# A change to a kernel

A Trainium2 kernel in raw Bass. Each change is traced through the code before it is run; then its result is given, and at the end why.

## The inputs

From the reference program:

~~~python
D_MODEL = 1024
BATCH = 1
SEQ = 512
DEPTH = 1
HEAD_DIM = 64
N_SB = 4
N_MOBA = 4
N_FOX = 4
N_DSA = 4
BRANCH_W = 4 * HEAD_DIM
N_BRANCH = 4
Q_BLOCK = 128
MOBA_BLOCK = 256
MOBA_TOPK = 3
MOBA_Q_CHUNK = 32
DSA_TOPK = 256
IDX_HEADS = 8
IDX_DIM = 32
T5_BUCKETS = 32
T5_MAX_DIST = 128
D_FF = 2816
CONV_W = 3
RMS_EPS = 1e-6
NEG_BIG = -1e30
IN_SIZES = (
    [BRANCH_W] * 3
    + [BRANCH_W] * 3
    + [BRANCH_W] * 3 + [N_FOX]
    + [BRANCH_W, HEAD_DIM, HEAD_DIM]
    + [IDX_HEADS * IDX_DIM, IDX_DIM, IDX_HEADS]
)
P_IN = int(sum(IN_SIZES))
IN_SPLITS = tuple(int(v) for v in np.cumsum(IN_SIZES)[:-1])
DEPTH_2 = 2
MIX_WIDTH = D_MODEL
N_GROUPS = 4
GROUP_WIDTH = MIX_WIDTH // N_GROUPS
EPS = 1e-6
ROPE_THETA = 10000.0
MLA_HEADS = 4
MLA_NOPE = 64
MLA_ROPE = 32
MLA_V = GROUP_WIDTH // MLA_HEADS
MLA_Q_LORA = 256
MLA_KV_LORA = 128
ATTN_BLOCK = 128
SG_HEADS = 4
SG_CHUNK = 128
SG_HALF = GROUP_WIDTH
HG_HEADS = 4
HG_KEY = 128
HG_VAL = GROUP_WIDTH // HG_HEADS
RET_QK = 64
def setup_inputs(seed=0):
    out = dict(first_inputs(seed))
    for name, value in second_inputs(seed + 1).items():
        if name != "x":
            out[name + "_2"] = value
    return out
def setup_inputs(seed=0):
    import zlib
    import numpy as np
    out = dict(_drawn_inputs(seed))
    spreads = {}
    factors = {}
    for name, (base, spread) in spreads.items():
        noise = np.random.default_rng([zlib.crc32(name.encode()), seed]).standard_normal(out[name].shape)
        drawn = base * np.exp(spread * noise) if base else spread * noise
        out[name] = __import__('jax').numpy.asarray(drawn.astype(out[name].dtype))
    for name, factor in factors.items():
        out[name] = (out[name] * factor).astype(out[name].dtype)
    return out
~~~

## The kernel

This version passes the check below. Parts that the changes do not touch are left out, as marked.

~~~python
import itertools
from contextlib import ExitStack
import numpy as np
import concourse.bass as bass
from concourse import mybir
F32 = mybir.dt.float32
F32R = mybir.dt.float32r
BF16 = mybir.dt.bfloat16
U8 = mybir.dt.uint8
I32 = mybir.dt.int32
ACT = mybir.ActivationFunctionType
ALU = mybir.AluOpType
AX = mybir.AxisListType
P = 128
S = 512
TT = S // P
D = 1024
DC = D // P
# ... lines 19 to 22 left out
LAYERS = 2
EPS = 1e-6
# ... lines 25 to 28 left out
PIECE = 1024
ARENA = 26920
OPERANDS = 18432
MLA_D = 96
# ... lines 33 to 48 left out
A_ROWS = dict(mix=0, ffn=8, fin1=16, fin2=24, conv_b=32)
A_NROWS = 32 + 2 * FC
# ... lines 51 to 69 left out
    what = BEHIND.get(unit - 1)
# ... lines 71 to 75 left out
def constants():
# ... lines 77 to 91 left out
    cols = np.zeros((P, 4))
# ... lines 93 to 127 left out
    key = [np.exp((P - 1 - p).astype(f32) * g) for g in lg]
# ... lines 129 to 148 left out
    def up(self, *what):
        self.n += self.unit
        if what:
            self.same(*what)
        return self.sem, self.unit
    def same(self, *what):
        assert what not in self.book.marks, what
        self.book.marks[what] = (self.name, self.n)
class Engine(Count):
    def at(self, *what):
        known = self.book.known
        if known is None:
            return self.sem, 1
        name, n = known.marks[what]
        return self.book.sems[name], n
    def last(self):
        return self.sem, self.n
def program(nc, x, out, k, scratch, book):
# ... lines 167 to 172 left out
    pcol = sb("pcol", [P, A_NROWS // 4 * 4])
# ... lines 174 to 188 left out
    eps = sb("eps", [P, 1])
# ... lines 190 to 193 left out
    wh, wl = sb("wh", [P, 2, PIECE], F32R), sb("wl", [P, 2, PIECE], F32R)
    lcol = sb("lcol", [P, LAYERS * L_NROWS])
    ones = sb("ones", [P, 3, P])
    nrm = sb("nrm", [P, 3, S])
# ... lines 198 to 201 left out
    def area(n, at=None):
# ... lines 203 to 240 left out
    bias = area(4096).rearrange("p (h u) -> p h u", h=8)
# ... lines 242 to 245 left out
    def operand(at, n=DC):
# ... lines 247 to 256 left out
    sq, total = chunks(area(1024, OPERANDS)), chunks(area(1024))
# ... lines 258 to 270 left out
    outrow = area(4096, 8192).rearrange("p (i d) -> p i d", i=TT)
    sg4 = chunks(area(2048), 4)
    scaled = chunks(area(2048), 4)
# ... lines 274 to 322 left out
    bank = [ctx.enter_context(nc.psum_tensor(f"bank{i}", [P, S], F32)) for i in range(8)]
    SC, PT, OB = bank[4:6], bank[6], bank[7]
# ... lines 325 to 331 left out
    T = Engine(book, book.sems["tensor_done"], "tensor_done")
    V = Engine(book, book.sems["vector_done"], "vector_done")
    A = Engine(book, book.sems["scalar_done"], "scalar_done")
# ... lines 335 to 337 left out
    rounded_read = book.sems["rounded_read"]
# ... lines 339 to 346 left out
    pair_of = {}
# ... lines 348 to 351 left out
    ident = C("ident")
    @block.sync
    def _(sp):
# ... lines 355 to 447 left out
        up = k["w_up"][0]
# ... lines 449 to 510 left out
    def _(pool):
# ... lines 512 to 525 left out
    def _(pe):
        slabs = {}
        turn = [0]
        def slab_start(key, wide=False, ring=2, by_banks=False):
# ... lines 530 to 538 left out
        def second_bank(key):
            before = out_of[key]
            if before and before[0] in BY_BANKS:
                pe.wait_ge(*T.at("evac", *before))
        def piece_split(part):
            pe.wait_ge(split, 2 * used_at.n + part)
        def piece_used(ins, *what):
            ins.then_inc(*used.up(*what))
            used_at.up()
        def products(psum, cols, rhs, wait=True, middle=None, whole=True):
# ... lines 549 to 563 left out
        def piece_cols(c0=0, width=P, n=P):
            p = used_at.n % 2
            return lambda w, i: w[:, p, i * width + c0:i * width + c0 + n]
        def gemm_fm(key, rhs, ready=None, order=range(DC), wide=False, late=DC):
# ... lines 568 to 573 left out
        def fm_steps(key, rhs, ready, order, wide, late):
# ... lines 575 to 581 left out
            for at, end, b in steps:
# ... lines 583 to 586 left out
                for i in order[at:end]:
                    xhi, xlo = rhs[i]
# ... lines 589 to 605 left out
        def gemm_half(key, rhs, b, wide=False, middle=None):
            s = slab_start(key, wide, 2, True) if b == 0 else pair_of[key]
            if b:
                second_bank(key)
            ins = products(bank[2 * s + b][:, :], piece_cols(), rhs, middle=middle)
            piece_used(ins, *(("gemm", *key) if b else ("gemm0", *key)))
        def token_major(s, rhs, cols, both_parts=None, middle=None, pieces=2, key=None):
# ... lines 613 to 633 left out
        def gemm_tm(key, rhs, middle=None):
# ... lines 635 to 643 left out
        def parts(a, b, n):
            return [(a[:, i, :], b[:, i, :]) for i in range(n)]
        now = [0]
        def grains_fm(key, rhs, ring=2):
            s = slab_start(key, False, ring, True)
            last = len(rhs) - 1
            for b in range(2):
                o, cols = bank[2 * s + b][:, :], piece_cols()
# ... lines 652 to 667 left out
        def grains_tm(key, rhs, ring=2):
# ... lines 669 to 698 left out
        xk, yk, mk = parts(xh, xl, DC), parts(yh, yl, DC), parts(mh, ml, DC)
        def squares(tag, psum, n=0):
# ... lines 701 to 743 left out
        def attentions(runs, between, start):
            n = NH * TT
            def scores(v):
                tag, queries, keys, mask, _ = runs[v // n]
# ... lines 748 to 760 left out
            for v in range(len(runs) * n):
                tag, _, _, _, value = runs[v // n]
# ... lines 763 to 819 left out
        def second_slab(key):
            s = slab_start(key)
            cols = piece_cols()
# ... lines 823 to 860 left out
        def behind(names, key, u, middle=None):
# ... lines 862 to 897 left out
        def gate_or_branch(what, b, g=0, n=0, middle=None):
# ... lines 899 to 913 left out
        def branch(key, rhs2, wide=False, middle=None):
# ... lines 915 to 920 left out
        def branches(key, j, rhs2):
            banks = []
            piece_split(1)
            for c in range(4):
# ... lines 925 to 930 left out
                psum, cols = banks[c], piece_cols(c * P, 512)
# ... lines 932 to 936 left out
            for c, psum in enumerate(banks):
                cols = piece_cols(c * P, 512)
# ... lines 939 to 980 left out
        for what in LAST:
# ... lines 982 to 987 left out
        def ffn(tag, rhs, after, far, between=lambda q, kk: None):
# ... lines 989 to 995 left out
            for q in range(4):
                s = slab_start((tag, "d", q), True)
                for kk in range(FC // 2):
# ... lines 999 to 1002 left out
                    def cols(w, i, b):
                        a = g % 2 * 512 + i * 256 + b * P
                        return w[:, p, a:a + P]
                    def first(b):
                        for i in range(2):
                            xhi, xlo = hid[2 * kk + i]
# ... lines 1009 to 1043 left out
        for l in range(LAYERS):
# ... lines 1045 to 1090 left out
            def latent_keys():
# ... lines 1092 to 1095 left out
                ins.then_inc(*T.up("gemm", "uk", l))
# ... lines 1097 to 1197 left out
            def mean_square(tag, c, psum, src):
                pe.wait_ge(*T.at("gsq", tag, c, l))
                pe.matmul(psum[:, :], C("group"), src, start=True, stop=True).then_inc(*T.up("gms", tag, c, l))
# ... lines 1201 to 1333 left out
            assert done_at["hg", l] == LATENT + 11, done_at
            proj(f"lout{l}", lout_in, LOUT_ORDER, lout_first)
            def ple_turn(q, kk):
                if (q, kk) in ((2, 5), (3, 7)):
                    c = q - 2
                    pe.wait_ge(*T.at("pin", l))
                    if c:
                        pe.wait_ge(*T.at("p_split", l, 0))
                    for i in range(TT):
                        ins = pe.transpose(OB[:, i * P:i * P + P], pin[:, i, c * P:c * P + P], ident)
                    ins.then_inc(*T.up("p_turned", l, c))
            ffn(f"g{l}", yk, f"f2{l}", True, ple_turn)
            def out_turn(c):
                pe.wait_ge(*T.at("scaled", c))
                if c >= 2:
                    pe.wait_ge(*T.at("out_row", c - 2))
# ... lines 1350 to 1355 stand in the diff
                for b, psum in enumerate((PT, OB)):
                    ins = products(psum[:, :], piece_cols(), yk)
                    piece_used(ins, *(("gemm", *key) if b else ("gemm0", *key)))
# ... lines 1359 to 1364 stand in the diff
                    squares(f"pl{l}", PT)
# ... lines 1366 to 1381 stand in the diff
            s = evac_start(key)
            for b in range(2):
                ins = act.activation(dst[b], bank[2 * s + b][:, :], f, scale=scale)
                ins.then_inc(*A.up("evac" if b else "evac0", *key))
        def evac_start(key):
            act.wait_ge(*A.at("gemm", *key))
            return pair_of[key]
        def copy_tm(key, dst, f=ACT.Copy):
            copy_pair(key, [dst[:, 2 * b:2 * b + 2, :].rearrange("p i d -> p (i d)") for b in range(2)], f=f)
        def first_parts(tag, src, dst, ready="xn", begin=0, scale=1.0):
            for i, a in enumerate(src):
                if i < begin:
                    continue
                if ready:
                    act.wait_ge(*A.at(*((ready, i) if ready == "mixed" else (ready, tag, i))))
                act.activation(dst[:, i, :], a, ACT.Copy, scale=scale).then_inc(*A.up("xh", tag, i))
        def normed_input(tag, after, c, gain, dst, first_gain=None):
            act.wait_ge(*A.at("added", after, c))
            act.activation(dst[:, c, :], h[:, c, :], ACT.Copy, scale=gain[:, c:c + 1]).then_inc(*A.up("xh", tag, c))
            square(tag, c)
            if first_gain is not None:
                act.activation(sq2[:, c % 2, :], h[:, c, :], ACT.Square, scale=first_gain[:, c:c + 1])\
                    .then_inc(*A.up("sq", tag, 1, c))
        def square(tag, c):
            if c >= 2:
                act.wait_ge(*A.at("summed", tag, max(c - 2, 1)))
            act.activation(sq[:, c % 2, :], h[:, c, :], ACT.Square).then_inc(*A.up("sq", tag, 0, c))
# ... lines 1409 to 1413 left out
        def other_table(f):
            resident[0] = f
            return f
        def root(psum, *what, log=nrm[:, 0, :], y=nrm[:, 1, :]):
            ln_exp()
            act.wait_ge(*A.at(*what))
            act.activation(log, psum, ACT.Ln, bias=eps[:, 0:1]).then_inc(*A.up())
            act.wait_ge(*A.last())
            act.activation(y, log, ACT.Exp, scale=-0.5).then_inc(*A.up("rt", *what[1:]))
# ... lines 1423 to 1425 left out
        def attention(tag, between, begun, ahead):
            def expo(u):
                n = (head_block(u)[1] + 1) * P
                act.wait_ge(*A.at("negmax", tag, u))
                if u >= 2:
                    act.wait_ge(*A.at("turned", tag, u - 2))
                act.activation(lprob[:, u % 2, 0:n], SC[u % 2][:, 0:n], ACT.Exp, bias=stat[:, u % 2, 1:2],
# ... lines 1433 to 1435 left out
            for u in range(NH * TT):
# ... lines 1437 to 1441 left out
                act.wait_ge(*A.at("turned", tag, u))
                act.activation(lprobT[:, u % 2, 0:n], PT[:, 0:n], ACT.Copy).then_inc(*A.up("probT", tag, u))
# ... lines 1444 to 1447 left out
                if u % (2 * TT) == 2 * TT - 1:
                    c = u // (2 * TT)
                    act.wait_ge(*A.at("pv", tag, u))
                    act.activation(cq[:, c, :], OB[:, :], ACT.Copy).then_inc(*A.up("o", tag, c))
        def attentions(tags, between):
# ... lines 1453 to 1461 left out
            for v in range(len(tags) * m):
# ... lines 1463 to 1466 left out
                act.wait_ge(*A.at("turned", tag, u))
                act.activation(probT[:, u % 2, 0:n], PT[:, 0:n], ACT.Copy).then_inc(*A.up("probT", tag, u))
# ... lines 1469 to 1472 left out
        def out_half(tag, u, b):
            c = u // (2 * TT)
            act.wait_ge(*A.at("pv", tag, u))
            if b and c == 0:
                act.wait_ge(*A.at("branch_split", b - 1))
                if b >= 2:
                    act.wait_ge(*A.at("evac", "branch", b - 2, DC // 2 - 1))
            act.activation(attn[:, c, :], OB[:, :], ACT.Copy).then_inc(*A.up("o", tag, c))
            act.wait_ge(*A.last())
            act.activation(op_hi[:, b % 2 * 2 + c, :], attn[:, c, :], ACT.Copy).then_inc(*A.up("branch_first", b, c))
        def gate_on(b, g, dst):
            s = evac_start(("gate", b, g))
            if b < 3 and 4 * b + g >= 2:
                act.wait_ge(*A.at("evac", "branch", *divmod(4 * b + g - 2, DC // 2)))
            for c in range(2):
                act.activation(dst[:, c, :], bank[2 * s + c][:, :], other_table(ACT.Tanh), scale=0.5)\
                    .then_inc(*A.up("evac" if c else "evac0", "gate", b, g))
        def decay_table(hh):
            s = evac_start(("fxt", hh))
            act.wait_ge(*A.at("score_used", "mb", 2 * TT * (hh // 2) + 2 * TT - 2 + hh % 2))
            act.activation(bias[:, hh, :], bank[2 * s][:, :], ACT.Copy).then_inc(*A.up("evac", "fxt", hh))
        def latent_rows_in():
# ... lines 1495 to 1497 left out
            act.activation(zlog[0:NH, 0:S], bank[2 * s + 1][HD:HD + NH, :], ACT.Copy).then_inc(*A.up())
# ... lines 1499 to 1510 left out
        def stick_breaking():
            def soft3(u):
# ... lines 1513 to 1519 left out
                act.activation(a, a, ACT.Exp, scale=-1.0).then_inc(*A.up())
                act.wait_ge(*A.last())
                act.activation(a, a, ACT.Ln, bias=1.0).then_inc(*A.up("soft", u))
            ln_exp()
            soft3(0)
            for u in range(NH * TT):
# ... lines 1526 to 1529 left out
                act.activation(prob[:, u % 2, 0:n], prob[:, u % 2, 0:n], ACT.Exp).then_inc(*A.up("prob", "sb", u))
                if u % 2 and u + 1 < NH * TT:
                    soft3(u + 1)
                act.wait_ge(*A.at("turned", "sb", u))
                act.activation(probT[:, u % 2, 0:n], PT[:, 0:n], ACT.Copy).then_inc(*A.up("probT", "sb", u))
# ... lines 1535 to 1550 left out
        act.activation(pcol[:, 0:DC], bank[0][:, 0:DC], ACT.Copy).then_inc(*A.up("gain"))
# ... lines 1552 to 1560 left out
        for c in range(DC):
            act.wait_ge(*A.at("h_in", c))
            act.activation(squared[c], h[:, c, :], ACT.Square).then_inc(*A.up("sq", "mix", c))
# ... lines 1564 to 1567 left out
        act.activation(pcol[:, DC:A_NROWS], PT[:, DC:A_NROWS], ACT.Copy).then_inc(*A.up())
        act.activation(convw.rearrange("p j c -> p (j c)"), PT[:, 128:128 + 6 * FC], ACT.Copy).then_inc(*A.up())
        act.activation(lcol[:, :], PT[:, 264:264 + n], ACT.Copy).then_inc(*A.up("cols_in"))
        act.wait_ge(*A.at("t5a"))
        act.activation(t5_rev[0:8, P:P + S], OB[0:8, :], ACT.Copy).then_inc(*A.up("t5_kept"))
# ... lines 1573 to 1576 left out
        def first_values():
            act.wait_ge(*A.at("rcol_mix"))
            act.activation(rcol[:, :], OB[:, 0:TT], ACT.Copy).then_inc(*A.up("rcol_mix_in"))
            s = evac_start(("sbv",))
            act.wait_ge(*A.at("rcol_mix_in"))
            for i in range(TT):
                act.activation(sbv[:, i, :], bank[2 * s + i // 2][:, i % 2 * 256:i % 2 * 256 + 256], ACT.Copy,
                               scale=rcol[:, i:i + 1])\
# ... lines 1585 to 1588 left out
            act.dma_start(bias, toeplitz).then_inc(*spills.up("bias"))
# ... lines 1590 to 1600 left out
        act.activation(a, zlog[0:NH, 0:S], ACT.Abs).then_inc(*A.up())
        act.wait_ge(*A.last())
        act.activation(a, a, ACT.Exp, scale=-1.0).then_inc(*A.up())
        act.wait_ge(*A.last())
        act.activation(a, a, ACT.Ln, bias=1.0).then_inc(*A.up("zsoft"))
        def later(v):
            done = ready(v)
            if done and done[0] == "gate":
                _, b, g = done
# ... lines 1610 to 1612 left out
            if v == 35:
                act.wait_ge(*A.at("lb_in"))
                act.activation(nrm[:, 2, 0:8], nrm[:, 2, 0:8], ACT.Exp).then_inc(*A.up("lb_exp"))
# ... lines 1616 to 1619 left out
        def ffn(tag, after, far, between=lambda n: None):
# ... lines 1621 to 1623 left out
            for n in range(FC):
                t = tg[:, n % 2, :]
                act.wait_ge(*A.at("scaled_gate", tag, n))
                act.activation(t, t, other_table(ACT.Silu)).then_inc(*A.up("silu", tag, n))
# ... lines 1628 to 1630 left out
        def conv_ffn():
            root(PT[:, :], "ms", "ffn", 0)
            for n in range(FC):
                for a in range(2):
                    ch, at = n + a * FC, n % 2 * 2 + a
                    act.wait_ge(*A.at("padded", n, a))
                    act.activation(conv[:, at, :], padded[:, at, 0:S], ACT.Identity, scale=convw[:, 0, ch:ch + 1],
                                   bias=pcol[:, A_ROWS["conv_b"] + ch:A_ROWS["conv_b"] + ch + 1])\
# ... lines 1639 to 1641 left out
                act.activation(g, g, other_table(ACT.Gelu)).then_inc(*A.up("gelu", n))
                act.wait_ge(*A.at("product", "c", n))
                act.activation(hidden_at(n, False)[0], g, ACT.Copy).then_inc(*A.up("hh", "c", n))
        def sincos(n):
            if n in range(6, 10):
                act.wait_ge(*A.at("angle", n - 6))
                act.activation(rope[:, n - 6, :], rope[:, n - 6, :], other_table(ACT.Sin)).then_inc(*A.up("sin", n - 6))
# ... lines 1649 to 1656 left out
        for l in range(LAYERS):
# ... lines 1658 to 1661 left out
            def sigmoids(j):
                act.wait_ge(*A.at("evac", "hf", j, l))
                for i in (2 * j, 2 * j + 1):
                    act.activation(hS[:, i, :], hS[:, i, :], other_table(ACT.Sigmoid)).then_inc(*A.up("sigmoid", i, l))
            def keys(j):
                act.wait_ge(*A.last())
                for i in (2 * j, 2 * j + 1):
                    act.activation(hk[:, i, :], hS[:, i, :], ACT.Identity, scale=lbs[:, l, 2, i:i + 1],
                                   bias=lbs[:, l, 1, i:i + 1]).then_inc(*A.up("hk", i, l))
# ... lines 1671 to 1675 left out
            def head_exps(hh):
                act.wait_ge(*A.at("summed", hh, l))
# ... lines 1678 to 1683 left out
                act.activation(hT[:, 1, :], hS[:, hh, :], ACT.Exp).then_inc(*A.up())
# ... lines 1685 to 1687 left out
                act.activation(dend[:, hh % 2, :], ends, ACT.Exp).then_inc(*A.up("head_exp", hh, l))
            def rows_in(name, dst, f=ACT.Copy, tiles=range(TT)):
                s = evac_start((name, l))
                for i in tiles:
                    act.activation(dst[:, i, :], bank[2 * s + i // 2][:, i % 2 * 256:i % 2 * 256 + 256], f,
                                   scale=rcol[:, i:i + 1])\
# ... lines 1694 to 1706 left out
            def latent_in(n):
# ... lines 1708 to 1714 left out
                if done_at["rot", 0, l] == n:
                    s = evac_start(("rot", 0, l))
                    for hh in range(NH):
                        ins = act.activation(qh[hh][HD:MLA_D, :], bank[2 * s][32 * hh:32 * hh + 32, :], ACT.Copy,
                                             scale=MLA_D ** -0.5)
# ... lines 1720 to 1728 left out
            def group_square(tag, c, dst, src):
                act.activation(dst, src, ACT.Square).then_inc(*A.up("gsq", tag, c, l))
# ... lines 1731 to 1735 left out
            act.activation(rcol[:, :], PT[:, 0:TT], ACT.Copy).then_inc(*A.up("rcol_in", l))
# ... lines 1737 to 1741 left out
            def exps(n):
                hh, lv = divmod(n, UNIT_LEVELS)
                j = hh * DIAGONAL + lv
                if lv == QUAD:
                    act.wait_ge(*A.at("lvl_d", hh, lv, l))
                    act.wait_ge(*A.at("lvl", n - 2, l))
                    act.activation(hQ[:, j % 2, :], hE[:, j % 2, :], ACT.Exp).then_inc(*A.up())
                    act.activation(hK[:, j % 2, :], hE[:, j % 2, :], ACT.Exp, scale=-1.0)\
                        .then_inc(*A.up("lvl_e", hh, lv, l))
                if lv == 0:
                    act.wait_ge(*A.at("summed", hh, l))
# ... lines 1753 to 1757 left out
                    act.activation(minus_ends, ends, ACT.Copy, scale=-1.0).then_inc(*A.up("minus_ends", hh, l))
                    for i in range(TT):
                        c = slice(i * P, i * P + m)
                        act.activation(hE[:, j % 2, c], hS[:, hh, c], ACT.Exp, scale=-1.0,
                                       bias=hS[:, hh, i * P + m - 1:i * P + m]).then_inc(*A.up())
# ... lines 1763 to 1767 left out
                elif lv < QUAD:
                    act.wait_ge(*A.at("lvl_d", hh, lv, l))
                    e = hE[:, j % 2, :].rearrange("p (n two m) -> p n two m", two=2, m=LEVELS[lv])
                    act.activation(e[:, :, 0, :], e[:, :, 0, :], ACT.Exp, scale=-1.0).then_inc(*A.up())
                    act.activation(e[:, :, 1, :], e[:, :, 1, :], ACT.Exp).then_inc(*A.up("lvl_e", hh, lv, l))
            exps(0)
            for n in range(UNITS):
# ... lines 1775 to 1785 left out
                if lv == 2:
                    act.wait_ge(*A.at("kd_turned", hh, l))
                    act.activation(kdT, PT[:, 0:3 * P], ACT.Copy).then_inc(*A.up("kdT", hh, l))
# ... lines 1789 to 1792 left out
                if n == 2:
                    act.wait_ge(*A.at("evac", "ckv", l))
                    for i, t in enumerate((gnt[:, 1, :], qtmp)):
                        act.activation(t, cq[:, i, :], ACT.Square).then_inc(*A.up("sq", f"q{l}", i))
                    act.activation(gnt[:, 0, :], ckv, ACT.Square).then_inc(*A.up("sq", f"kv{l}", 0))
# ... lines 1798 to 1810 left out
                if (hh, lv) == (2, 3):
                    act.wait_ge(*A.at("hg_pv", 1, l))
                    act.activation(hn[:, 0, :], OB[:, :], ACT.Copy).then_inc(*A.up("gin", "h", 0, l))
# ... lines 1814 to 1818 left out
            def begun():
                act.wait_ge(*A.at("hg_pv", 3, l))
                act.activation(hn[:, 1, :], OB[:, :], ACT.Copy).then_inc(*A.up("gin", "h", 1, l))
# ... lines 1822 to 1833 left out
            def between(u):
                if u == 0:
                    root(OB[:, :], "gms", "h", 1, l, y=gnt[:, 1, :])
                if done_at["zv", l] == LATENT + u - 1:
                    rows_in("zv", zv, tiles=range(2, TT))
                    act.wait_ge(*A.last())
                    for i in (0, 2):
                        a = zv[:, i:i + 2, :]
                        act.activation(a, a, other_table(ACT.Gelu)).then_inc(*A.up(*(("zv", l) if i else ())))
                    gelu_or_silu("zu", zu, ACT.Gelu)
                    ln_exp()
                if u == 1:
                    for c in range(2):
                        act.wait_ge(*A.at("ret_turned", c, l))
                        for hh in (2 * c, 2 * c + 1):
# ... lines 1849 to 1851 left out
                            act.activation(views[0], views[1], ACT.Copy, scale=R("key", hh, 1))\
# ... lines 1853 to 1865 left out
                if u == 8:
                    act.wait_ge(*A.at("sgvar", l))
                    act.activation(sgst[:, :, 3], sgst[:, :, 1], ACT.Ln, bias=eps[:, 0:1]).then_inc(*A.up())
                    act.wait_ge(*A.last())
                    act.activation(sgst[:, :, 3], sgst[:, :, 3], ACT.Exp, scale=-0.5).then_inc(*A.up("sgroot", l))
                if done_at["rg", l] == LATENT + u - 1:
                    gelu_or_silu("rg", rgate, other_table(ACT.Silu))
                    ln_exp()
                if u == 15:
                    gelu_or_silu("hg", hgate, other_table(ACT.Silu))
# ... lines 1876 to 1888 left out
                normed_input(f"f2{l}", f"lout{l}", c, lgain(l, "ffn2"), yh)
            ffn(f"g{l}", f"f2{l}", True)
            for c in range(DC):
                if c == 6:
                    act.wait_ge(*A.at("early_used", f"g{l}"))
                    for n in range(2):
                        act.wait_ge(*A.at("p_turned", l, n))
                        act.activation(op_hi[:, n, :], OB[:, :], ACT.Copy).then_inc(*A.up("p_first", l, n))
                normed_input(f"pl{l}", f"g{l}", c, lgain(l, "ple"), yh)
            root(PT[:, :], "ms", f"pl{l}", 0)
            def out_row(c):
                act.wait_ge(*A.at("out_turned", c))
                act.activation(outrow[:, :, c * P:c * P + P],
                               (PT, OB)[c % 2][:, :].rearrange("p (i d) -> p i d", i=TT), ACT.Copy)\
                    .then_inc(*A.up("out_row", c))
            def gate_half(j, c):
# ... lines 1905 to 1913 stand in the diff
                    return
# ... lines 1915 to 1945 stand in the diff
            v.wait_ge(*V.at("gemm", *key))
            return pair_of[key]
        def last():
            v.wait_ge(*V.last())
        def tt(out, a, b, op, *what):
            v.tensor_tensor(out, a, b, op).then_inc(*V.up(*what))
        def ts(out, a, s1, s2, op0, op1, *what):
            if op1 is None:
                v.tensor_scalar(out, a, s1, None, op0).then_inc(*V.up(*what))
            else:
                v.tensor_scalar(out, a, s1, s2, op0, op1).then_inc(*V.up(*what))
        def stt(out, a, s, b, op0, op1, *what):
            v.scalar_tensor_tensor(out=out, in0=a, scalar=s, in1=b, op0=op0, op1=op1).then_inc(*V.up(*what))
        def newton(x, y, t, *what):
            v.reciprocal(y, y).then_inc(*V.up())
            last()
# ... lines 1962 to 1965 left out
            ts(t, t, -0.5, 1.5, ALU.mult, ALU.add)
# ... lines 1967 to 1969 left out
        def rstd_first(x, tag, y=nrm[:, 1, :], t=nrm[:, 2, :]):
            v.wait_ge(*V.at("rt", *tag))
            last()
            stt(t, x, EPS, y, ALU.add, ALU.mult, "ms_read", *tag)
        def rstd_last(tag, dst=None, y=nrm[:, 1, :], t=nrm[:, 2, :]):
# ... lines 1975 to 1977 left out
            stt(t, t, -0.5, y, ALU.mult, ALU.mult)
            last()
            stt(y if dst is None else dst, y, 1.5, t, ALU.mult, ALU.add, "rstd", *tag)
            last()
        def rstd(x, tag, dst=None):
# ... lines 1983 to 1988 left out
        def attention(tag, emptied, between, behind_peak):
            def peak(u):
# ... lines 1991 to 1995 left out
                ts(stat[:, u % 2, 1:2], stat[:, u % 2, 0:1], -1.0, None, ALU.mult, None, "negmax", tag, u)
            def shares(u):
# ... lines 1998 to 2001 left out
                ts(lprob[:, u % 2, 0:n], lprob[:, u % 2, 0:n], stat[:, u % 2, 3:4], None, ALU.mult, None,
                   "prob", tag, u)
            for u in range(NH * TT):
# ... lines 2005 to 2007 left out
                emptied(u)
# ... lines 2009 to 2013 left out
        def attentions(runs, emptied, between):
            m = NH * TT
            def peak(w):
# ... lines 2017 to 2023 left out
                if w == 0:
                    v.wait_ge(*V.at("bias"))
                if w >= 2:
                    v.wait_ge(*V.at("turned", runs[(w - 2) // m][0], (w - 2) % m))
# ... lines 2028 to 2065 left out
        def gate_branch(b, g, gate, tmp):
            s = evac_start(("branch", b, g))
            v.wait_ge(*V.at("evac", "gate", b, g))
# ... lines 2069 to 2080 left out
        v.memset(eps[:, :], EPS).then_inc(*V.up("eps"))
        v.memset(ones[:, 0, :], 1.0 / D).then_inc(*V.up())
        v.memset(ones[:, 1, :], 1.0 / 256).then_inc(*V.up())
        v.memset(ones[:, 2, :], 1.0 / 128).then_inc(*V.up())
# ... lines 2085 to 2091 left out
        for c in range(1, DC):
            v.wait_ge(*V.at("sq", "mix", c))
# ... lines 2094 to 2102 left out
        for c in range(DC + 1):
            if c == 2:
                first_out(("sbk",), sbk, 1.0)
                v.wait_ge(*V.at("const"))
                v.tensor_copy(ident16[:, :], ident).then_inc(*V.up())
# ... lines 2108 to 2164 left out
        for u in range(NH * TT):
# ... lines 2166 to 2171 left out
            if u >= 2:
                v.wait_ge(*V.at("turned", "sb", u - 2))
# ... lines 2174 to 2183 left out
        for i in range(1, TT):
            w = (i + 1) * P
            acc = sel[:, i - 1, 0:w]
# ... lines 2187 to 2199 left out
        def largest_behind(u):
            for n in ROUNDS[u]:
                i, round_no = n // (TOPK // 8) + 1, n % (TOPK // 8)
                acc = sel[:, i - 1, 0:(i + 1) * P]
                last()
                v.max(top8, acc).then_inc(*V.up())
# ... lines 2206 to 2219 left out
        def emptied(w):
# ... lines 2221 to 2227 left out
            if done and done[0] == "branch":
                _, b, g = done
# ... lines 2230 to 2250 left out
        def summed(tag, c, n=0):
            part = (sq, sq2)[n]
            v.wait_ge(*V.at("sq", tag, n, c))
            if c:
                last()
                tt(total[:, n, :], part[:, 0, :] if c == 1 else total[:, n, :], part[:, c % 2, :], ALU.add,
                   *(("summed", tag, c) if n == 0 else ()))
            if c == DC - 1:
                V.same("acc", tag, n)
        def added(tag, c, psum, scale, done, *what):
# ... lines 2261 to 2276 left out
        def down(tag, scale, then, gain, hi, lo, stats=1, between=lambda q: None):
# ... lines 2278 to 2291 left out
        def gated(tag, after, far, between=lambda n: None):
# ... lines 2293 to 2380 left out
        for l in range(LAYERS):
# ... lines 2382 to 2462 left out
            def masked(n):
                hh, lv, _ = place(n)
# ... lines 2465 to 2579 left out
            def emptied(u):
# ... lines 2581 to 2665 left out
            def spatial_out(c):
# ... lines 2667 to 2670 left out
                stt(y.rearrange("p (i t) -> p i t", i=TT), bank[3][:, :].rearrange("p (i t) -> p i t", i=TT),
# ... lines 2672 to 2689 left out
            attention(f"ml{l}", emptied, between, behind_peak)
# ... lines 2691 to 2694 left out
            def ple_in(q):
                if q == 3:
                    for n in range(2):
                        v.wait_ge(*V.at("p_first", l, n))
                        tt(op_lo[:, n, :], OB[:, :], op_hi[:, n, :].bitcast(F32), ALU.subtract, "p_split", l, n)
            down(f"g{l}", 0.5, f"pl{l}", g("ple"), yh, yl, 1, ple_in)
            rstd(PT[:, :], (f"pl{l}", 0))
            def gate_in(j, c):
                tag = f"p{l}"
                if c == 0:
                    v.wait_ge(*V.at("gemm0", "gate", tag, j))
                    s = pair_of["gate", tag, j]
                else:
                    s = evac_start(("gate", tag, j))
                tt(sg4[:, j % 2 * 2 + c, :], bank[2 * s + c][:, :], r, ALU.mult,
                   *(("evac", "gate", tag, j) if c else ("gate_in", tag, j)))
                if c == 0:
                    V.same("evac0", "gate", tag, j)
            def gate_half(j, c):
                tag, a = f"p{l}", sg4[:, j % 2 * 2 + c, :]
                if j == 3:
                    gate_in(j, c)
                s = evac_start(("branch", tag, j))
                v.wait_ge(*V.at("sigmoid", tag, 2 * j + c))
                tt(a, a, bank[2 * s + c][:, :], ALU.mult, *(("evac", "branch", tag, j) if c else ()))
                hc = h[:, 2 * j + c, :]
                last()
# ... lines 2722 to 2749 stand in the diff
        "sg_ln_2", "sg_w_s_2", "sg_b_s_2", "hg_lb_logits_2", "hg_norm_2", "ret_norm_2", "w_out_2", "ffn2_norm_2",
        "ffn2_w_gate_2", "ffn2_w_up_2", "ffn2_w_down_2", "ple_norm_2", "ple_w_proj_2", "ple_w_gate_2",
        "final_norm_2"]
def build(nc, arrays, known=None):
    k = {n: nc.dram_tensor(f"in_{n}", a.shape, mybir.dt.from_np(a.dtype), kind="ExternalInput").ap()
         for n, a in arrays.items()}
    out = nc.dram_tensor("out_0", (1, S, D), F32, kind="ExternalOutput").ap()
    scratch = nc.dram_tensor("t5_by_distance", (8, 640), F32).ap()
    book = Book(known)
    program(nc, k["x"][0], out[0], k, scratch, book)
    return book
def kernel(**inputs):
    import concourse.bacc as bacc
    from concourse.bass_utils import run_bass_kernel_spmd
    arrays = {n: np.ascontiguousarray(inputs[n]) for n in _INS}
    arrays["const"] = np.concatenate(list(constants().values()), 1)
# ... lines 2766 to 2768 left out
    uq = arrays["mla_w_uq_2"].reshape(LAYERS, -1, NH, MLA_D)
    split_columns = [uq[..., 0:HD].reshape(LAYERS, -1, NH * HD), uq[..., HD:].reshape(LAYERS, -1, NH * (MLA_D - HD))]
# ... lines 2771 to 2776 left out
~~~

## The check

Each version is built for the chip and then run in the instruction-level simulator with its race detector on. The run must end, and the outputs must be finite and agree with the reference within bounds. A version can fail by a data race, a semaphore race, a deadlock, NaN or inf, wrong values, a read of memory that it has not written, or a refusal by the build. The simulator fills memory that was never written with NaN and refuses most reads of bytes that still belong to an earlier tile.

## Change 1, to the kernel above

~~~diff
--- before.py
+++ after.py
@@ -1350,6 +1350,27 @@
                 for i in range(TT):
                     ins = pe.transpose((PT, OB)[c % 2][:, i * P:i * P + P], scaled[:, c % 4, i * P:i * P + P], ident)
                 ins.then_inc(*T.up("out_turned", c))
+            def last_gate(key):
+                gemm_half(key, yk, 0, True)
+                out_turn(4)
+                second_bank(key)
+                o, cols = bank[2 * pair_of[key] + 1], piece_cols()
+                piece_split(1)
+                for t in range(2):
+                    c = slice(t * 256, t * 256 + 256)
+                    for i, (xhi, xlo) in enumerate(yk):
+                        pe.matmul(o[:, c], cols(wh, i), xhi[:, c], start=(i == 0), stop=False)
+                        ins = pe.matmul(o[:, c], cols(wh, i), xlo[:, c], start=False, stop=False)
+                    if t:
+                        ins.then_inc(rounded_read, 1)
+                    else:
+                        out_turn(5)
+                        piece_split(2)
+                    for i, (xhi, _) in enumerate(yk):
+                        ins = pe.matmul(o[:, c], cols(wl, i), xhi[:, c], start=False, stop=(i == DC - 1))
+                    if t == 0:
+                        ins.then_inc(*T.up("gate_early"))
+                piece_used(ins, "gemm", *key)
             def gate_apart(key):
                 pe.wait_ge(*T.at("ms_read", f"pl{l}", 0))
                 pair_of[key] = 3
@@ -1359,6 +1380,8 @@
             for j in range(4):
                 if l < LAYERS - 1 and j == 1:
                     gate_apart(("gate", f"p{l}", j))
+                elif l == LAYERS - 1 and j == 3:
+                    last_gate(("gate", f"p{l}", j))
                 else:
                     gemm_fm(("gate", f"p{l}", j), yk, f"pl{l}" if j == 0 else None, wide=True)
                 if j == 0:
@@ -1366,16 +1389,27 @@
                     pe.wait_ge(*T.at("p_split", l, 1))
                 if j % 2 == 0:
                     branches(("branch", f"p{l}"), j, parts(op_hi, op_lo, 2))
-                if l == LAYERS - 1 and j:
+                if l == LAYERS - 1 and 0 < j < 3:
                     out_turn(2 * j - 2)
                     out_turn(2 * j - 1)
         out_turn(DC - 2)
         fin_ms = bank[2 * pair_of["gate", f"p{LAYERS - 1}", 3]]
-        pe.wait_ge(*T.at("acc", "fin", 0))
+        pe.wait_ge(*T.at("summed", "fin", DC - 3))
+        pe.wait_ge(*T.at("sq", "fin", 0, DC - 2))
         for i in range(TT):
-            ins = pe.matmul(fin_ms[:, i:i + 1], total[:, 0, i * P:i * P + P], ones[:, 0, 0:1], start=True, stop=True)
-        ins.then_inc(*T.up("ms", "fin"))
-        out_turn(DC - 1)
+            for part in (total, sq):
+                pe.matmul(fin_ms[:, i:i + 1], part[:, 0, i * P:i * P + P], ones[:, 0, 0:1], start=part is total, stop=False)
+        for t in range(2):
+            pe.wait_ge(*T.at("last_sq", t))
+            for i in (2 * t, 2 * t + 1):
+                ins = pe.matmul(fin_ms[:, i:i + 1], sq[:, 1, i * P:i * P + P], ones[:, 0, 0:1], start=False, stop=True)
+            ins.then_inc(*T.up("ms", "fin", t))
+            pe.wait_ge(*T.at("last_scaled", t))
+            if t == 0:
+                pe.wait_ge(*T.at("out_row", DC - 3))
+            for i in (2 * t, 2 * t + 1):
+                ins = pe.transpose(OB[:, i * P:i * P + P], scaled[:, 3, i * P:i * P + P], ident)
+            ins.then_inc(*T.up("last_turned", t))
     @block.scalar
     def _(act):
         def copy_pair(key, dst, scale=1.0, f=ACT.Copy):
@@ -1905,9 +1939,6 @@
                 tag, a = f"p{l}", sg4[:, j % 2 * 2 + c, :]
                 act.wait_ge(*A.at("evac", "gate", tag, j) if c else A.at("gate_in", tag, j))
                 act.activation(a, a, other_table(ACT.Sigmoid)).then_inc(*A.up("sigmoid", tag, 2 * j + c))
-                if l == LAYERS - 1 and j == 3 and c:
-                    out_row(4)
-                    out_row(5)
                 c = 2 * j + c
                 if l < LAYERS - 1:
                     normed_input(f"f1{l + 1}", tag, c, lgain(l + 1, "ffn1"), xh)
@@ -1915,31 +1946,59 @@
                 act.wait_ge(*A.at("added", tag, c))
                 if c >= 4:
                     act.wait_ge(*A.at("out_turned", c - 4))
-                if c == DC - 1:
-                    square("fin", c)
-                act.activation(scaled[:, c % 4, :], h[:, c, :], ACT.Copy,
-                               scale=pcol[:, A_ROWS["fin2"] + c:A_ROWS["fin2"] + c + 1]).then_inc(*A.up("scaled", c))
-                if c < DC - 1:
-                    square("fin", c)
-            for j in range(4):
+                gain_scaled(c, slice(0, S), "scaled", c)
+                square("fin", c)
+            def gain_scaled(c, t, *what):
+                act.activation(scaled[:, c % 4, t], h[:, c, t], ACT.Copy,
+                               scale=pcol[:, A_ROWS["fin2"] + c:A_ROWS["fin2"] + c + 1]).then_inc(*A.up(*what))
+            for j in range(4 if l < LAYERS - 1 else 3):
                 gate_half(j, 0)
                 gate_half(j, 1)
                 if l == LAYERS - 1 and j in (1, 2):
                     out_row(2 * j - 2)
                     out_row(2 * j - 1)
-        out_row(DC - 2)
-        a = nrm[:, 0, 0:TT]
+        parts = [slice(0, 256), slice(256, S)]
+        tag = f"p{LAYERS - 1}"
+        act.wait_ge(*A.at("gate_in", tag, 3))
+        act.activation(sg4[:, 2, :], sg4[:, 2, :], other_table(ACT.Sigmoid)).then_inc(*A.up("sigmoid", tag, 6))
+        out_row(4)
+        out_row(5)
+        act.wait_ge(*A.at("last_in", 0))
+        act.activation(sg4[:, 3, parts[0]], sg4[:, 3, parts[0]], ACT.Sigmoid).then_inc(*A.up("last_sigmoid", 0))
+        act.wait_ge(*A.at("added", tag, 6))
+        square("fin", 6)
+        gain_scaled(6, slice(0, S), "scaled", 6)
+        act.wait_ge(*A.at("last_added", 0))
+        act.wait_ge(*A.at("summed", "fin", 5))
+        act.activation(sq[:, 1, parts[0]], h[:, 7, parts[0]], ACT.Square).then_inc(*A.up("last_sq", 0))
+        gain_scaled(7, parts[0], "last_scaled", 0)
+        act.wait_ge(*A.at("last_in", 1))
+        act.activation(sg4[:, 3, parts[1]], sg4[:, 3, parts[1]], ACT.Sigmoid).then_inc(*A.up("last_sigmoid", 1))
         ln_exp()
-        act.wait_ge(*A.at("ms", "fin"))
-        act.activation(a, bank[2 * pair_of["gate", f"p{LAYERS - 1}", 3]][:, 0:TT], ACT.Ln, bias=eps[:, 0:1]).then_inc(*A.up())
-        act.wait_ge(*A.last())
-        act.activation(nrm[:, 1, 0:TT], a, ACT.Exp, scale=-0.5).then_inc(*A.up("rt", "fin"))
-        out_row(DC - 1)
-        act.wait_ge(*A.at("rstd", "fin"))
-        act.wait_ge(*A.last())
-        for i in (2, 3):
+        def last_root(t):
+            c = slice(2 * t, 2 * t + 2)
+            act.wait_ge(*A.at("ms", "fin", t))
+            act.activation(nrm[:, 0, c], bank[2 * pair_of["gate", tag, 3]][:, c], ACT.Ln, bias=eps[:, 0:1]).then_inc(*A.up())
+            act.wait_ge(*A.last())
+            act.activation(nrm[:, 1, c], nrm[:, 0, c], ACT.Exp, scale=-0.5).then_inc(*A.up("rt", "fin", t))
+        def last_row(t):
+            act.wait_ge(*A.at("last_turned", t))
+            act.activation(outrow[:, 2 * t:2 * t + 2, 7 * P:D],
+                           OB[:, parts[t]].rearrange("p (i d) -> p i d", i=2), ACT.Copy).then_inc(*A.up("last_row", t))
+        def row_scaled(i):
+            act.wait_ge(*A.at("rstd", "fin", i // 2))
+            act.wait_ge(*A.at("out_row", 6))
+            act.wait_ge(*A.last())
             act.activation(outrow[:, i, :], outrow[:, i, :], ACT.Copy, scale=nrm[:, 1, i:i + 1])\
                 .then_inc(*A.up("out_ready", i))
+        last_root(0)
+        last_row(0)
+        act.wait_ge(*A.at("last_added", 1))
+        gain_scaled(7, parts[1], "last_scaled", 1)
+        last_root(1)
+        last_row(1)
+        row_scaled(1)
+        row_scaled(3)
     @block.vector
     def _(v):
         def evac_start(key):
@@ -2722,28 +2781,52 @@
                 tt(hc, hc, a, ALU.add, "added", tag, 2 * j + c)
                 if l < LAYERS - 1:
                     normed_rest(f"f1{l + 1}", 2 * j + c, lgain(l + 1, "ffn1"), xh, xl)
-                summed(f"f1{l + 1}" if l < LAYERS - 1 else "fin", 2 * j + c)
+                if l < LAYERS - 1 or j < 3:
+                    summed(f"f1{l + 1}" if l < LAYERS - 1 else "fin", 2 * j + c)
             for j in range(4):
                 if j < 3:
                     gate_in(j, 0)
                     gate_in(j, 1)
                 gate_half(j, 0)
-                gate_half(j, 1)
-        x, y, t = bank[2 * pair_of["gate", f"p{LAYERS - 1}", 3]][:, 0:TT], nrm[:, 1, 0:TT], nrm[:, 2, 0:TT]
-        v.wait_ge(*V.at("rt", "fin"))
+                if l < LAYERS - 1 or j < 3:
+                    gate_half(j, 1)
+        tag = f"p{LAYERS - 1}"
+        gate, proj_out = pair_of["gate", tag, 3], pair_of["branch", tag, 3]
+        parts = [slice(0, 256), slice(256, S)]
+        v.wait_ge(*V.at("gemm", "branch", tag, 3))
+        for n, c in enumerate(parts):
+            a, hc = sg4[:, 3, c], h[:, 7, c]
+            v.wait_ge(*V.at(*(("gemm", "gate", tag, 3) if n else ("gate_early",))))
+            tt(a, bank[2 * gate + 1][:, c], r[:, c], ALU.mult, "last_in", n)
+            v.wait_ge(*V.at("last_sigmoid", n))
+            tt(a, a, bank[2 * proj_out + 1][:, c], ALU.mult)
+            last()
+            tt(hc, hc, a, ALU.add, "last_added", n)
         last()
-        stt(t, x, EPS, y, ALU.add, ALU.mult)
-        last()
-        tt(t, t, y, ALU.mult)
-        last()
-        stt(t, t, -0.5, y, ALU.mult, ALU.mult)
-        last()
-        stt(y, y, 1.5, t, ALU.mult, ALU.add, "rstd", "fin")
-        last()
-        v.wait_ge(*V.at("out_row", DC - 1))
-        for i, c in ((0, slice(0, D // 2)), (0, slice(D // 2, D)), (1, slice(0, D))):
-            ts(outrow[:, i, c], outrow[:, i, c], y[:, i:i + 1], None, ALU.mult, None,
-               *(("out_first",) if c.stop < D else ("out_ready", i)))
+        tt(sq[:, 1, parts[1]], h[:, 7, parts[1]], h[:, 7, parts[1]], ALU.mult, "last_sq", 1)
+        v.wait_ge(*V.at("out_turned", 6))
+        v.tensor_copy(outrow[:, :, 6 * P:7 * P], PT[:, :].rearrange("p (i d) -> p i d", i=TT)).then_inc(*V.up("out_row", 6))
+        def last_rstd(n):
+            c = slice(2 * n, 2 * n + 2)
+            x, y, t = bank[2 * gate][:, c], nrm[:, 1, c], nrm[:, 2, c]
+            v.wait_ge(*V.at("rt", "fin", n))
+            last()
+            stt(t, x, EPS, y, ALU.add, ALU.mult)
+            last()
+            tt(t, t, y, ALU.mult)
+            last()
+            stt(t, t, -0.5, y, ALU.mult, ALU.mult)
+            last()
+            stt(y, y, 1.5, t, ALU.mult, ALU.add, "rstd", "fin", n)
+            last()
+            v.wait_ge(*V.at("last_row", n))
+        def row_scaled(i, c, *what):
+            ts(outrow[:, i, c], outrow[:, i, c], nrm[:, 1, i:i + 1], None, ALU.mult, None, *what)
+        last_rstd(0)
+        row_scaled(0, slice(0, D // 2), "out_first")
+        row_scaled(0, slice(D // 2, D), "out_ready", 0)
+        last_rstd(1)
+        row_scaled(2, slice(0, D), "out_ready", 2)
 _INS = ["x", "norm_mix_g", "norm_ffn_g", "norm_final_g", "w_in", "fox_b_f", "t5_bias", "w_gate", "w_branch", "w_out",
         "w_up", "conv_w", "conv_b", "w_down", "p_2", "positions_2", "ffn1_norm_2", "ffn1_w_gate_2", "ffn1_w_up_2",
         "ffn1_w_down_2", "mix_norm_2", "w_in_2", "mla_q_norm_2", "mla_w_uq_2", "mla_kv_norm_2", "mla_w_ukv_2",
~~~

### Trace

1. The hunks in order.
 - PE `last_gate`: the last gate product is split into bank `2*s` in full, then bank `2*s+1` in column halves, with `gate_early` and `rounded_read`, and with `out_turn(4)` and `out_turn(5)` in between.
 - PE tail: `fin_ms` (columns 0:4 of the gate's first bank) is summed from `total`, `sq[:,0]` and `sq[:,1]`. Chunk 7 is turned in two halves into OB.
 - ACT `gate_half`: out rows 4 and 5 move out of it, and `gain_scaled` takes a slice.
 - ACT tail: adds sigmoids, squares, scaling, `last_root`, `last_row` and `row_scaled`.
 - DVE: chunk 7 is done in halves. `summed("fin", 6)` and `summed("fin", 7)` are dropped, out row 6 is copied by DVE, and the rstd is done in halves.

2. Order of the new waits. Could they form a cycle?
 - PE at j=3 runs bank 0 of the gate, then `out_turn(4)`, which needs `scaled 4` and `out_row 2`. Both come from ACT's loop at j=2, and `out_row(2)` needs `out_turned 2`, which PE issued at its own j=2.
 - `out_turn(5)` needs `scaled 5` and `out_row 3`, from the same trip.
 - ACT then takes `gate_in 3` and `out_row(4)`, `out_row(5)`, both already supplied.
 - DVE runs `gate_half(3,0)`, giving `gate_in` and `added 6`, and then `last_in 0`. ACT gives `last_sigmoid 0` before it waits for `added 6`.
 - DVE gives `last_added 0` and `last_in 1`. ACT waits for exactly these before `last_sigmoid 1`. PE's `out_turn(6)` needs `scaled 6` and `out_row 4`, both issued by then.
 No cycle appears in the printed lines.

3. Reuse of `scaled`. Chunk 6 overwrites slot 2 and chunk 7 overwrites slot 3, and the explicit `out_turned` waits no longer cover them. ACT's `out_row(4)` waits for `out_turned 4`, a later completion on PE's counter than those of chunks 2 and 3. The Trainium skill's TensorE page states that matmuls complete in program order, so slots 2 and 3 have been read. Closed.

4. Reuse of `sq` and `total`.
 - Chunk 6 goes to `sq[:,0]`, and `square` waits for `summed 4`.
 - Chunk 7's first half goes to `sq[:,1]` after `act.wait_ge(*A.at("summed", "fin", 5))`, which covers the read of chunk 5.
 - DVE writes the second half after its own `last()`.
 - `total` holds chunks 0 to 5. PE waits for `summed 5`, `sq 6` and each `last_sq`, so all eight chunks are fed in, once each.
 The operands are right; what remains is the PSUM accumulation.

5. The first `fin_ms` loop by hand. The line is `start=part is total, stop=False`, with four one-column outputs in one 2 KiB bank, each over all 128 partitions.
 - i=0: `total` with start=True clears the bank's bits and overwrites column 0, setting its bit. `sq[:,0]` with start=False adds. Column 0 holds chunks 0 to 6.
 - i=1: `total` with start=True clears the bits of the whole bank in all four quadrants, column 0's included. Column 0's data stays. Column 1 then gets chunks 0 to 6.
 - i=2: the bits of columns 0 and 1 are clear, and column 2 is filled.
 - i=3: the bits of columns 0 to 2 are clear. Only column 3's bit is set.
 The skill's PSUM page describes this: a first matmul clears the written bits over the whole bank × written quadrants, not over its own columns, and a later matmul without it overwrites where the bit is clear.

6. The second loop, against that state.
 - t=0, i=0: `sq[:,1]` is multiplied in with `start=False` while column 0's bit is clear. The product overwrites chunks 0 to 6, and column 0 is left with the chunk 7 sum alone.
 - t=0, i=1: the same for column 1.
 - t=1, i=2: the same for column 2.
 - t=1, i=3: column 3's bit is set, so it adds and is right.
 Could a line in between set the bits again? Between the loops PE waits only. Between t=0 and t=1 its writes go to OB, another bank. Nothing repairs them.
 The mean square of token tiles 0, 1 and 2 is therefore about one eighth of the true value if the chunks are alike, so the rstd is about 2.8 times too large. The value stays positive and finite. DVE's `last_rstd` reads `x` from the same columns, so its Newton step refines toward the wrong number.
 The removed code had one matmul per column, start and stop both True, with nothing accumulated afterwards. That is why clearing the other columns' bits did no harm there.

7. `last_gate`, bank `2*s+1`. Does start=True at t=1 spoil columns 0:256? It clears their bits, but that group has already had both its `wh` products and its `wl` products, with stop at the last. The data is kept. The values are right.

8. The same bank, concurrent access. PE raises `gate_early` on the last t=0 product and goes straight to the t=1 matmuls into columns 256:512. DVE waits for `gate_early` and reads columns 0:256 with `tt(a, bank[2 * gate + 1][:, c], r[:, c], ...)`. Its other wait, branch 3, comes from `branches` at j=2 and has passed. The bytes are disjoint but the bank and quadrants are shared. The PSUM page gives this pairing as a collision on hardware, disjoint columns included. Whether the race detector judges by bank or by bytes is not printed. This remains a real second fault.

9. `fin_ms` again. ACT's `last_root(0)` reads columns 0:2, while PE's t=1 matmuls wait for DVE's `last_sq 1`, which is not ordered after that read. The bytes are disjoint and the bank is shared, so this is the same kind of exposure, dependent on timing.

10. OB and `outrow`.
 - The t=0 transposes wait for `out_row 5`, the last reader of OB.
 - The t=1 transposes wait for `last_scaled 1`, which ACT issues after `last_row(0)` on its FIFO queue.
 - DVE copies PT into row chunk 6 after `out_turned 6`. ACT's `row_scaled` waits for `out_row 6`.
 - DVE's own scaling follows its copy, with `last()` before it, and waits for `last_row`.
 Tile 0 is scaled in two column ranges and tile 2 in one, on DVE; tiles 1 and 3 on ACT. Each is covered once.

11. Legality. The DVE ops each take at most one PSUM tensor, and PE writes only PSUM. The `products` body with its `rounded_read` count is left out, so the new increment's match with it cannot be checked in full.

12. Weighing. By the PSUM page's clearing rule, the overwritten sums of step 6 follow from program order on PE alone. They put three of the four token tiles off by a factor near 2.8, far past any bound. The shared-bank read of step 8 comes earlier in time, but it counts only if the check judges PSUM by bank. The forecast is finite, wrong output, with a bank conflict as the alternative.

Verdict before the run: it gives wrong values (chance of passing: 4 in 100).

### Result

The version failed with a data race.

~~~text
PsumBankConflict: PSUM bank conflict (core 0): DVE READ(bank1) and the earlier PE WRITE(bank1) both use PSUM bank 1, partitions 0-31, and nothing orders them: the earlier instruction is PE instruction #13873 and engine DVE is only synchronized with PE instructions through #13854.
Prior Instruction I-22638 :  PE Matmult out=[dt.float32@bank1_set+256:[[512, 128], [1, 256]]] in=[dt.float32r@arena_rounded_49_set+1280:[[26920, 128], [1, 256]], dt.float32r@wl_set+1280:[[2048, 128], [1, 128]]] start_tensor_calc=False stop_tensor_calc=False tile_size=(128, 128) tile_position=(0, 0) 
Current Instruction I-29802 : DVE TensorTensor wait:S[tensor_done]>=468 out=[dt.float32@arena_set+13824:[[26920, 128], [1, 256]]] in=[dt.float32@bank1_set:[[512, 128], [1, 256]], dt.float32@nrm_set+512:[[1536, 128], [1, 256]]] op=AluOpType.mult  update:S[vector_done]++1
~~~

## Trying a fix

Step 8 found it: DVE READ(bank1), I-29802, is `last_in` 0, synchronized through PE #13854; PE WRITE(bank1), #13873, is a `wl` product at column 256. The halves need separate banks. Steps 6 and 9 need completed column groups and separate `fin_ms` banks.

~~~diff
--- before.py
+++ after.py
@@ -1355,7 +1355,10 @@
                 out_turn(4)
                 second_bank(key)
-                o, cols = bank[2 * pair_of[key] + 1], piece_cols()
+                cols = piece_cols()
                 piece_split(1)
                 for t in range(2):
+                    o = bank[2 * pair_of[key] + 1 - t]
+                    if t:
+                        pe.wait_ge(*T.at("gate_in", *key[1:]))
                     c = slice(t * 256, t * 256 + 256)
                     for i, (xhi, xlo) in enumerate(yk):
@@ -1394,14 +1397,12 @@
                     out_turn(2 * j - 1)
         out_turn(DC - 2)
-        fin_ms = bank[2 * pair_of["gate", f"p{LAYERS - 1}", 3]]
         pe.wait_ge(*T.at("summed", "fin", DC - 3))
         pe.wait_ge(*T.at("sq", "fin", 0, DC - 2))
-        for i in range(TT):
-            for part in (total, sq):
-                pe.matmul(fin_ms[:, i:i + 1], part[:, 0, i * P:i * P + P], ones[:, 0, 0:1], start=part is total, stop=False)
         for t in range(2):
+            fin_ms = bank[2 * pair_of["gate", f"p{LAYERS - 1}", 3] + 1 - t]
             pe.wait_ge(*T.at("last_sq", t))
             for i in (2 * t, 2 * t + 1):
-                ins = pe.matmul(fin_ms[:, i:i + 1], sq[:, 1, i * P:i * P + P], ones[:, 0, 0:1], start=False, stop=True)
+                for n, part in enumerate((total[:, 0, :], sq[:, 0, :], sq[:, 1, :])):
+                    ins = pe.matmul(fin_ms[:, i:i + 1], part[:, i * P:i * P + P], ones[:, 0, 0:1], start=n == 0, stop=n == 2)
             ins.then_inc(*T.up("ms", "fin", t))
             pe.wait_ge(*T.at("last_scaled", t))
@@ -1979,5 +1980,5 @@
             c = slice(2 * t, 2 * t + 2)
             act.wait_ge(*A.at("ms", "fin", t))
-            act.activation(nrm[:, 0, c], bank[2 * pair_of["gate", tag, 3]][:, c], ACT.Ln, bias=eps[:, 0:1]).then_inc(*A.up())
+            act.activation(nrm[:, 0, c], bank[2 * pair_of["gate", tag, 3] + 1 - t][:, c], ACT.Ln, bias=eps[:, 0:1]).then_inc(*A.up())
             act.wait_ge(*A.last())
             act.activation(nrm[:, 1, c], nrm[:, 0, c], ACT.Exp, scale=-0.5).then_inc(*A.up("rt", "fin", t))
@@ -2798,5 +2799,5 @@
             a, hc = sg4[:, 3, c], h[:, 7, c]
             v.wait_ge(*V.at(*(("gemm", "gate", tag, 3) if n else ("gate_early",))))
-            tt(a, bank[2 * gate + 1][:, c], r[:, c], ALU.mult, "last_in", n)
+            tt(a, bank[2 * gate + 1 - n][:, c], r[:, c], ALU.mult, "last_in", n)
             v.wait_ge(*V.at("last_sigmoid", n))
             tt(a, a, bank[2 * proj_out + 1][:, c], ALU.mult)
@@ -2809,5 +2810,5 @@
         def last_rstd(n):
             c = slice(2 * n, 2 * n + 2)
-            x, y, t = bank[2 * gate][:, c], nrm[:, 1, c], nrm[:, 2, c]
+            x, y, t = bank[2 * gate + 1 - n][:, c], nrm[:, 1, c], nrm[:, 2, c]
             v.wait_ge(*V.at("rt", "fin", n))
             last()
~~~

The second gate half waits for `gate_in` 3 and then uses bank `2*s`, so `gate_early` releases an undisturbed bank. `last_sq` t orders each `fin_ms` bank after its `last_in` read, and every column finishes its three-matmul group before the next starts. The bank swap is applied in both readers. The added wait closes no printed cycle. What remains is the unprinted `rounded_read` count, the piece counters and SP's waits, which could still hide a fault. Chance of passing: 80 in 100.

The patched version passed the check.

The run confirms the patched version under the check; it was not run on a chip. The patch cures the conflict. "The halves need separate banks" and "need completed column groups and separate `fin_ms` banks" overstate. A wait for the whole product would also do for the gate. For step 6, by the PSUM page's clearing rule one start per bank would do on a chip, and for step 9 a wait on ACT's and DVE's reads before the later matmuls. It gives up summing `total` and `sq[:, 0]` before `last_sq` 0, and holds the second gate half until `gate_in` 3. No run tested the `fin_ms` hunks alone.

## Why change 1 failed

The Trainium skill's PSUM page gives the rule: a TensorE write and a VectorE read in one bank and quadrant collide even on disjoint columns. The message applies it wherever nothing orders the two. Before the change, `gate_in` read bank `2*s+1` only after `("gemm", "gate", tag, 3)`, which marks the end of the whole product. After it, `last_in` 0 waits only for `gate_early`, and PE goes on to write columns 256:512 of that bank. On a chip the harm comes if they overlap in time, with error 1004 and wrong reads.

The trace in hindsight. Step 8 found the exact pair, then set it aside: "Whether the race detector judges by bank or by bytes is not printed". Step 12 repeats this with "it counts only if the check judges PSUM by bank". The PSUM page, which step 8 itself cites, states the bank × quadrant rule. Step 8's pair also comes earlier in the program than the sums of steps 5 and 6, and no wait stands between its two sides. Step 12 ranked a wrong value above a conflict met during the run.

Steps 5 and 6 are sound by the PSUM page's clearing rule, though no run reached an output with those lines in place. The patched version finishes each column's three matmuls before the next column starts. It also puts the two halves of the mean squares in different banks, which removes the exposure of step 9.

To carry over. When a product is split so that another engine may read the first columns early, check that the later columns go to a different PSUM bank, or that a wait orders their writes against the read. Where a check runs with a race detector, rank such an unordered pair above a wrong value that shows only in the output.
